# A change to a kernel

A Trainium2 kernel in raw Bass. Each change is traced through the code before it is run; then its result is given, and at the end why.

## The inputs

From the reference program:

~~~python
D_MODEL = 1024
BATCH = 1
SEQ = 1024
DEPTH = 1
ATT_HEADS = 16
ATT_HEAD_DIM = 64
KV_LATENT = 128
IDX_HEADS = 8
IDX_DIM = 64
TOPK_MAX = 256
Q_BLOCK = 128
REL_BUCKETS = 32
REL_MAX_DIST = 128
SSM_INNER = 2 * D_MODEL
SSM_HEAD_DIM = 64
SSM_HEADS = SSM_INNER // SSM_HEAD_DIM
SSM_GROUPS = 4
SSM_HEADS_PER_GROUP = SSM_HEADS // SSM_GROUPS
SSM_STATE = 128
SSM_CONV = 4
SSM_CHUNK = 128
SSM_XBC = SSM_INNER + 2 * SSM_GROUPS * SSM_STATE
FFN_DIM = 2816
FFN_CONV = 3
EPS = 1e-6
IN_SPLITS = (
    ATT_HEADS * ATT_HEAD_DIM,
    KV_LATENT,
    IDX_HEADS * IDX_DIM,
    IDX_DIM,
    IDX_HEADS,
    SSM_INNER,
    SSM_XBC,
    SSM_HEADS,
    D_MODEL,
    D_MODEL,
)
IN_COLS = sum(IN_SPLITS)
MEM_TOKENS = 256
ROPE_THETA = 10000.0
RMS_EPS = 1e-6
NEG_INF = -1e30
MLA_HEADS = 8
Q_LORA = 256
KV_LORA = 128
MLA_NOPE = 64
MLA_ROPE = 32
MLA_QK = MLA_NOPE + MLA_ROPE
MLA_V = 64
MLA_W = MLA_HEADS * MLA_V
DIFF_HEADS = 4
DIFF_D = 32
DIFF_V = 2 * DIFF_D
MEM_HEADS = 4
def setup_inputs(seed=0):
    out = dict(first_inputs(seed))
    for name, value in second_inputs(seed + 1).items():
        if name != "x":
            out[name + "_2"] = value
    return out
def setup_inputs(seed=0):
    import zlib
    import numpy as np
    out = dict(_drawn_inputs(seed))
    spreads = {}
    factors = {'kv_norm': 5.002,
     'conv_ssm_b': 6.474,
     'conv_ffn_b': 7.479,
     'norm_g_2': 8.0,
     'mla_q_norm_g_2': 8.0,
     'mla_kv_norm_g_2': 8.0,
     'mla_qn_g_2': 8.0,
     'mla_kn_g_2': 8.0,
     'diff_qn_g_2': 8.0,
     'diff_kn_g_2': 8.0,
     'diff_lambda_2': 3.97,
     'diff_subln_g_2': 8.0,
     'mem_norm_g_2': 8.0,
     'mem_qn_g_2': 8.0,
     'mem_kn_g_2': 8.0}
    for name, (base, spread) in spreads.items():
        noise = np.random.default_rng([zlib.crc32(name.encode()), seed]).standard_normal(out[name].shape)
        drawn = base * np.exp(spread * noise) if base else spread * noise
        out[name] = __import__('jax').numpy.asarray(drawn.astype(out[name].dtype))
    for name, factor in factors.items():
        out[name] = (out[name] * factor).astype(out[name].dtype)
    return out
~~~

## The kernel

This version passes the check below. Parts that the changes do not touch are left out, as marked.

~~~python
import math
from contextlib import ExitStack
import numpy as np
import concourse.bass as bass
from concourse import mybir
F32 = mybir.dt.float32
BF16 = mybir.dt.bfloat16
I32 = mybir.dt.int32
ALU = mybir.AluOpType
ACT = mybir.ActivationFunctionType
AX = mybir.AxisListType
P = 128
S = 1024
D = 1024
TT = S // P
KT = D // P
EPS = 1e-6
HEADS, HD = 16, 64
LAT = 128
IDXH = 8
TOPK = 256
INNER = 2048
SSMH = 32
GROUPS = 4
HPG = SSMH // GROUPS
CONV = 4
FFN = 2816
FT = FFN // P
XT = (INNER + 2 * GROUPS * 128) // P
O_Q, O_C, O_QI, O_KI, O_WI, O_Z, O_X, O_DT, O_GA, O_GS = (
    0, 1024, 1152, 1664, 1728, 1736, 3784, 6856, 6888, 7912)
BUCKETS, REL_MAX = 32, 128
MEMT = 256
MLAH, NOPE, ROPE, MQK = 8, 64, 32, 96
DH, DD = 8, 32
MEMH = 4
LAM0 = 0.8 - 0.6 * math.exp(-0.3 * 0)
THETA = 10000.0
BIG = 1e30
LOW, TAKEN, SPLIT = -3e38, -3.4e38, -3.2e38
Kf = 1024
W_SLOTS = 8
def bucket_table():
    n = np.maximum(255 - np.arange(384), 0)
    exact = BUCKETS // 2
    large = exact + (np.log(np.maximum(n, 1).astype(np.float32) / exact)
                     / math.log(REL_MAX / exact) * (BUCKETS - exact)).astype(np.int32)
    b = np.where(n < exact, n, np.minimum(large, BUCKETS - 1))
    out = (b[None, :] == np.arange(BUCKETS)[:, None]).astype(np.float32)
    out[BUCKETS - 1] -= 1.0
    return out
def hybrid_two_blocks(nc, t):
    ctx = ExitStack()
    with ctx:
        def sb(name, shape, dt=F32):
            return ctx.enter_context(nc.sbuf_tensor(name, shape, dt))
        def sem(name):
            return ctx.enter_context(nc.semaphore(name))
        arena = sb("arena", [P, 49 * Kf])
        def at(off, *shape):
            o, n = int(off * Kf), int(np.prod(shape))
            v = arena[:, o:o + n]
            if len(shape) == 2:
                v = v.rearrange("p (a b) -> p a b", b=shape[1])
            if len(shape) == 3:
                v = v.rearrange("p (a b c) -> p a b c", b=shape[1], c=shape[2])
            return v
        ident = sb("ident", [P, P])
        tri = sb("tri", [P, P])
        after = sb("after", [P, P])
# ... lines 71 to 74 left out
        cols = sb("cols", [P, 4, P])
# ... lines 76 to 90 left out
        ROWS = [("dt_bias", r_dtb), ("a_log", r_alog), ("d_skip", r_dskip),
# ... lines 92 to 94 left out
        COLS = [("conv_ssm_w", 0, 0, CONV * XT), ("conv_ssm_b", 0, 96, XT), ("norm_mix", 0, 120, KT),
# ... lines 96 to 98 left out
        COL_ROWS = [128, 88, 88, 44]
        N_CONSTS = len(COLS) + 4
        def dram(name, shape):
            return nc.dram_tensor(name, shape, F32, kind="Internal").ap()
# ... lines 103 to 108 left out
        psum = ctx.enter_context(nc.psum_tensor("psum", [P, 8, 512], F32))
# ... lines 110 to 114 left out
        tile_of, before = {}, {}
        def bank(name, n=1):
            b = turn[0] if turn[0] + n <= 8 else 0
            turn[0] = (b + n) % 8
            before[name] = owner[b:b + n]
            used[b] += 1
            owner[b:b + n] = [(b, used[b])] * n
            tile_of[name] = (b, used[b], n)
            return psum_of(name)
        def psum_of(name):
            b, _, n = tile_of[name]
            return psum[:, b, :] if n == 1 else psum[:, b:b + n, :].rearrange("p a b -> p (a b)")
        def full(name):
            return filled[tile_of[name][0]]
        def completed(name):
            return filled[tile_of[name][0]], tile_of[name][1]
        def empty(name):
            return evacuated[tile_of[name][0]]
        def written(name):
            return evacuated[tile_of[name][0]], tile_of[name][1] + 1
        def vacated(name, k=0):
            b, count = before[name][k]
            return evacuated[b], count + 1
        wslot_in = [sem(f"wslot_in{i}") for i in range(W_SLOTS)]
        weights, slot_count = {}, [0] * W_SLOTS
        order = []
        spent_by = {}
        def weight(name, pieces, gate=0):
            i = len(order) % W_SLOTS
            base = arena[:, (41 + i) * Kf:(42 + i) * Kf]
            slot_count[i] += 16 * len(pieces)
            weights[name] = (i, slot_count[i])
            order.append((name, [(base[:, 0:f * g].rearrange("p (a b) -> p a b", b=g)[:, :, lo:hi], src)
                                 for f, g, lo, hi, src in pieces], gate))
        def loaded(name):
            i, count = weights[name]
            return wslot_in[i], count
        def weight_at(name, n):
            base = arena[:, (41 + weights[name][0]) * Kf:(42 + weights[name][0]) * Kf]
            return base[:, 0:(Kf // n) * n].rearrange("p (a b) -> p a b", b=n)
        def kp(ap):
            return ap.rearrange("(k p) n -> p k n", p=P)
        w_in = kp(t["w_in"][0])
        w_in2 = kp(t["w_in_2"][0])
        def w_cols(name, w, k0, kn, lo, n, gate=0):
            weight(name, [(kn, n, 0, n, w[:, k0:k0 + kn, lo:lo + n])], gate)
        def w_wide(name, w, kn, lo, n, gate=0):
            for k in range(0, kn, 2):
                w_cols((name, k), w, k, 2, lo, n, gate)
        weight("ki", [(8, 128, 0, 64, w_in[:, :, O_KI:O_KI + 64]), (8, 128, 64, 128, w_in[:, :, O_KI:O_KI + 64])])
        for j in range(4):
            w_cols(("qi", j), w_in, 0, 8, O_QI + P * j, P)
# ... lines 167 to 185 left out
            w_wide(("o", c), w_o, 8, 512 * c, 512)
        w_up, w_dn = kp(t["w_ffn_up"][0]), kp(t["w_ffn_down"][0])
        for j in range(FT):
            w_cols(("up", j, 0), w_up, 0, 8, P * j, P)
            w_cols(("up", j, 1), w_up, 0, 8, FFN + P * j, P)
        w_mem = kp(t["w_mem_kv_2"][0])
        w_wide(("dn", 0), w_dn, FT, 0, 512)
        w_wide("mem", w_mem, 8, 0, 512)
        w_wide(("dn", 1), w_dn, FT, 512, 512)
        IN2 = [(0, 416), (416, 512), (928, 512), (1440, 512), (1952, 512)]
        for c, (lo, n) in enumerate(IN2):
            w_wide(("in2", c), w_in2, 8, lo, n)
# ... lines 198 to 204 left out
        squared = sem("squared")
# ... lines 206 to 235 left out
        resid = sem("resid")
        x1_out = sem("x1_out")
        silu_made = sem("silu_made")
        ffn_made = sem("ffn_made")
        mem_in = sem("mem_in")
        nf_in = sem("nf_in")
        x3_out = sem("x3_out")
        pos_in = sem("pos_in")
        pads = sem("pads")
        dn_spent = sem("dn_spent")
# ... lines 246 to 278 left out
        def rings(l_off, p_offs, pt_off):
            return ([at(l_off + n, S) for n in range(2)], [at(q, S) for q in p_offs],
                    [at(pt_off + n, S) for n in range(3)])
# ... lines 282 to 301 left out
        x1 = at(0, TT, D)
        hsE, junkE = at(16, 2, D), at(18, D)
        h2T = at(8, KT, S)
        uF = [[at(0, 2 + S), at(1.125, 2 + S)], [at(2.25, 2 + S), at(3.375, 2 + S)]]
        accF = [[at(4.5, S), at(5.5, S)], [at(6.5, S), at(38, S)]]
        actT = at(16, FT, S)
        memx, memT, memkv, kmT = at(8, 2, D), at(10, KT, MEMT), at(40, 2, 512), at(11.25, 2, MEMT)
        nfb = at(12, D)
        h3T = at(16, KT, S)
        hs3, junkG = at(38, 2, D), at(24, D)
# ... lines 312 to 324 left out
        def rings_of(g):
            return A1 if g < N1 else A2
        stat_col, stat_n, stat_at = {}, {}, {}
        squared_n = {}
        def chain(name, col, width, by_act=False):
            stat_n[name] = len(stat_n) + 1
            stat_at[name] = (col, width)
# ... lines 332 to 355 left out
        for n in range(TT + 2):
            sq_order += ([("x3", n)] if n < TT else []) + ([("h3", n - 2)] if n >= 2 else [])
        squared_n = {name: n + 1 for n, name in enumerate(sq_order)}
        def stat_of(name, k=None):
            col, width = stat_at[name]
            return stat[:, col:col + width] if k is None else stat[:, col + k:col + k + 1]
        def rooted(name):
            return rstd_ready, stat_n[name]
        def bc(ap, n, axis=2):
            shape = list(ap.shape)
            return ap.unsqueeze(axis).broadcast_to(shape[:axis] + [n] + shape[axis:])
        block = ctx.enter_context(nc.Block())
        def chunks(n):
            return [(lo, min(n, lo + 512)) for lo in range(0, n, 512)]
        def unit(ph, i, nk, q, k, v, **more):
            return dict(ph=ph, i=i, nk=nk, q=q, k=k, v=v, **more)
# ... lines 372 to 403 left out
        def last_group(u):
            return (u["nk"] - 1) // 4
        def end_phase(eng):
            eng.drain()
            eng.sem_inc(phase_done, 1)
        @block.tensor
        def _(pe):
            def mm(out, lhsT, rhs, start=True, stop=True):
                return pe.matmul(out, lhsT, rhs, start=start, stop=stop)
            def tr(out, src):
                n = src.shape[0]
                return pe.transpose(out, src, ident[0:n, 0:n])
            def four(name, blocks):
                out = bank(name)
                pe.wait_ge(*vacated(name))
                for n, src in enumerate(blocks):
                    last = tr(out[:, n * P:(n + 1) * P], src)
                last.then_inc(full(name), 1)
            def stationary_weights(name, wnames, xT, both=False):
                for wn in wnames:
                    pe.wait_ge(*loaded(wn))
                if both:
                    out2 = bank(name, 2)
                    pe.wait_ge(*vacated(name))
                    pe.wait_ge(*vacated(name, 1))
                for half in range(2):
                    if both:
                        out = out2[:, half * 512:half * 512 + 512]
                    else:
                        out = bank((*name, half))
                        pe.wait_ge(*vacated((*name, half)))
                    n = 0
                    for wn in wnames:
                        w = weight_at(wn, P)
                        for k in range(8):
                            last = mm(out, w[:, k, :], xT[:, n, half * 512:half * 512 + 512],
                                      n == 0, n == 8 * len(wnames) - 1)
                            n += 1
                    if not both:
                        last.then_inc(full((*name, half)), 1)
                if both:
                    last.then_inc(full(name), 1)
                for wn in wnames:
                    spent_by[wn] = name if both else (*name, 1)
            def token_rows(name, n, kn, xT):
                for k in range(0, kn, 2):
                    pe.wait_ge(*loaded((name, k)))
                ws = [weight_at((name, k), n) for k in range(0, kn, 2)]
                for tt in range(TT):
                    out = bank((*name, tt))
                    pe.wait_ge(*vacated((*name, tt)))
                    for k in range(kn):
                        last = mm(out[:, 0:n], xT[:, k, tt * P:(tt + 1) * P], ws[k // 2][:, k % 2, :],
                                  k == 0, k == kn - 1)
                    last.then_inc(full((*name, tt)), 1)
                for k in range(0, kn, 2):
                    spent_by[(name, k)] = (*name, TT - 1)
# ... lines 461 to 506 left out
            def norm_tiles(key, src, n0, tiles, before=None):
                for tt in tiles:
                    pe.wait_ge(scaled, n0 + tt + 1)
                    for half in range(2):
                        four((key, tt, half), [src[:, tt % 2, (4 * half + n) * P:(4 * half + n + 1) * P] for n in range(4)])
# ... lines 512 to 572 left out
            def att_transposed(i):
                pe.wait_ge(*written(("O", HEADS * i + HEADS - 1)))
                for half in range(2):
                    four(("aT", i, half), [att[:, 0, (4 * half + n) * P:(4 * half + n + 1) * P] for n in range(4)])
# ... lines 577 to 617 left out
            NG = TT * GROUPS
# ... lines 619 to 662 left out
                    norm_tiles("h2", hsE, TT, [tt - 2])
            for k in range(0, 8, 2):
                spent_by[(("o", 1), k)] = ("o", 1, TT - 1)
            for tt in range(TT):
                for half in range(2):
                    pe.wait_ge(*written(("h2", tt, half)))
            end_phase(pe)
            pe.wait_ge(phase_done, 4 * 6)
            for j in range(FT):
                stationary_weights(("ug", j), [("up", j, 0)], h2T, True)
                stationary_weights(("uv", j), [("up", j, 1)], h2T, True)
            end_phase(pe)
            pe.wait_ge(phase_done, 4 * 7)
            def memory():
                norm_tiles("mx", hs3, 2 * TT, range(2))
                for tt in range(2):
                    for half in range(2):
                        pe.wait_ge(*written(("mx", tt, half)))
                for k in range(0, 8, 2):
                    pe.wait_ge(*loaded(("mem", k)))
                ws = [weight_at(("mem", k), 512) for k in range(0, 8, 2)]
                for tt in range(2):
                    out = bank(("mem", tt))
                    pe.wait_ge(*vacated(("mem", tt)))
                    for k in range(KT):
                        last = mm(out, memT[:, k, tt * P:(tt + 1) * P], ws[k // 2][:, k % 2, :], k == 0, k == KT - 1)
                    last.then_inc(full(("mem", tt)), 1)
                for k in range(0, 8, 2):
                    spent_by[("mem", k)] = ("mem", 1)
                pe.wait_ge(sq_ready, 1)
                four(("kmT",), [memkv[:, n % 2, (n // 2) * P:(n // 2 + 1) * P] for n in range(4)])
            for c in range(2):
                outs = [bank(("dn", c, tt)) for tt in range(TT)]
                for tt in range(TT):
                    pe.wait_ge(*vacated(("dn", c, tt)))
                for k in range(FT):
                    if k % 2 == 0:
                        pe.wait_ge(*loaded((("dn", c), k)))
                    w = weight_at((("dn", c), k - k % 2), 512)
                    for tt in range(TT):
                        last = mm(outs[tt], actT[:, k, tt * P:(tt + 1) * P], w[:, k % 2, :], k == 0, k == FT - 1)
                        if k == FT - 1:
                            last.then_inc(full(("dn", c, tt)), 1)
                    if k == FT - 1:
                        spent_by[(("dn", c), k - 1)] = ("dn", c, TT - 1)
                    elif k % 2:
                        last.then_inc(dn_spent, 1)
                        spent_by[(("dn", c), k - 1)] = c * (FT // 2 - 1) + k // 2 + 1
                if c == 0:
                    memory()
            norm_tiles("h3", hs3, 2 * TT + 2, range(TT))
# ... lines 714 to 769 left out
        def _(sp):
            def row_ap(name):
                a = t[name][0] if len(t[name].shape) > 1 else t[name]
                return a.rearrange("(k p) -> k p", p=P) if len(a.shape) == 1 else a.rearrange("j (k p) -> (j k) p", p=P)
# ... lines 774 to 786 left out
            def relative_bias():
                sp.wait_ge(*written("bias"))
                src = bias_row[0:HEADS, :].unsqueeze(1).broadcast_to([HEADS, P, 384])
                sp.dma_start(bias_d, src).then_inc(bias_out, 16)
                sp.wait_ge(bias_out, 16)
                src = bass.AP(bias_d.tensor, P - 1, [[384 - 1, P], [P * 384, HEADS], [1, 256]])
                sp.dma_start(biasT, src).then_inc(bias_in, 16)
            def gate_rows():
                sp.wait_ge(phase_done, 4 * 3)
                for c in range(TT):
                    if c >= 2:
                        sp.wait_ge(gated, c - 1)
                    sp.dma_start(zc[c % 2], z_d[c * P:(c + 1) * P, :]).then_inc(z_in[c % 2], 16)
            def branch_inputs():
                sp.dma_start(hTd.rearrange("p k s -> p (k s)"), hT_d).then_inc(back_in[0], 16)
                sp.dma_start(attTd.rearrange("p k s -> p (k s)"), attT_d).then_inc(back_in[1], 16)
            def residual():
                sp.wait_ge(phase_done, 4 * 5)
                sp.dma_start(x1, t["x"][0].rearrange("(a p) n -> p a n", p=P)).then_inc(x_again, 16)
            def mla_weights():
                sp.wait_ge(phase_done, 4 * 8)
                sp.dma_start(wuq, kp(t["w_uq_2"][0])).then_inc(w_small_in, 16)
                sp.dma_start(wukv, t["w_ukv_2"][0]).then_inc(w_small_in, 16)
            ahead = {"w_uk": relative_bias, ("so", 0, 0): gate_rows, ("gs", 0): branch_inputs,
                     ("up", 0, 0): residual, (("o2", 0), 0): mla_weights}
            names = [name for name, _, _ in order]
            for n, (name, pieces, gate) in enumerate(order):
                if name in ahead:
                    ahead[name]()
                if n >= W_SLOTS:
                    last = spent_by[names[n - W_SLOTS]]
                    if isinstance(last, int):
                        sp.wait_ge(dn_spent, last)
                    else:
                        sp.wait_ge(*completed(last))
                if gate:
                    sp.wait_ge(phase_done, 4 * gate)
                for dst, src in pieces:
                    sp.dma_start(dst, src).then_inc(wslot_in[n % W_SLOTS], 16)
                if n == len(order) - 1:
                    sp.dma_start(xo.rearrange("p a n -> p (a n)"), x3_d).then_inc(back_in[3], 16)
            for tt in range(TT):
                sp.wait_ge(*written(("o2", 1, tt)))
                sp.dma_start(t["out"][0, tt * P:(tt + 1) * P, :], xo[:, tt, :]).then_inc(out_done, 16)
            sp.wait_ge(out_done, 16 * TT)
        @block.gpsimd
        def _(pool):
            def power(*names):
                for name in names:
                    pool.wait_ge(mean_ready, stat_n[name])
                    v = stat_of(name)
                    pool.tensor_tensor(out=v, in0=v, in1=neghalf[:, 0:1].broadcast_to(list(v.shape)),
                                       op=ALU.pow).then_inc(rstd_ready, 1)
            for m, value in ((ident, 0.0), (tri, 1.0), (after, 1.0), (ones, 1.0), (strip, 0.0), (future, 0.0),
                             (neghalf, -0.5)):
                pool.memset(m if m is future else m[:, :], value)
            pool.drain()
# ... lines 844 to 866 left out
            NG = TT * GROUPS
# ... lines 868 to 881 left out
            power(*[("h2", i) for i in range(TT)])
            end_phase(pool)
            pool.wait_ge(phase_done, 4 * 6)
            for pair in uF:
                for u in pair:
                    pool.memset(u[:, 0:2], 0.0)
            pool.drain()
            pool.sem_inc(pads, 1)
            end_phase(pool)
            pool.wait_ge(phase_done, 4 * 7)
            power(("mem", 0), ("mem", 1), "memk")
            for n in range(TT + 2):
                if n < TT:
                    power(("x3", n))
# ... lines 896 to 908 left out
        def _(act):
            def copy(out, name, src=None, func=ACT.Copy, scale=1.0):
                act.wait_ge(*completed(name))
                src = psum_of(name) if src is None else src
                act.activation(out, src, func, scale=scale).then_inc(empty(name), 1)
            def square_sum(name, src, junk, k=None):
                act.drain()
                ins = act.activation(junk, src, ACT.Square, accum_out=stat_of(name, k))
                return ins
            def scale_tile(name, key, src, buf, tt, first=False):
                if not first and tt >= 2:
                    act.wait_ge(*completed((key, tt - 2, 1)))
                act.wait_ge(*rooted(name))
                r = stat_of(name)
                act.activation(buf[:, tt % 2, :], src, ACT.Copy, scale=r).then_inc(scaled, 1)
# ... lines 924 to 1030 left out
            NG = TT * GROUPS
# ... lines 1032 to 1068 left out
            for n in range(TT + 1):
                if n < TT:
                    act.wait_ge(*written(("o", 1, n)))
                    square_sum(("h2", n), x1[:, n, :], junkE).then_inc(squared, 1)
                if n >= 1:
                    scale_tile(("h2", n - 1), "h2", x1[:, n - 1, :], hsE, n - 1)
            act.dma_start(x1_d, x1.rearrange("p a n -> p (a n)")).then_inc(x1_out, 16)
            act.wait_ge(x1_out, 16)
            end_phase(act)
            act.wait_ge(phase_done, 4 * 6)
            for j in range(FT + 1):
                if j < FT:
                    if j >= 2:
                        act.wait_ge(ffn_made, j - 1)
                    copy(uF[j % 2][0][:, 2:2 + S], ("ug", j))
                    copy(uF[j % 2][1][:, 2:2 + S], ("uv", j))
                if j >= 1:
                    act.wait_ge(ffn_made, j)
                    g = accF[0][(j - 1) % 2]
                    act.activation(g, g, ACT.Silu).then_inc(silu_made, 1)
            end_phase(act)
            act.wait_ge(phase_done, 4 * 7)
            act.dma_start(memx, t["mem_2"][0].rearrange("(a p) n -> p a n", p=P)).then_inc(mem_in, 16)
            act.dma_start(x1.rearrange("p a n -> p (a n)"), x1_d).then_inc(back_in[2], 16)
            nf = t["norm_final"]
            act.dma_start(nfb, bass.AP(nf.tensor, nf.offset, [[0, P], [1, D]])).then_inc(nf_in, 16)
            lv = t["diff_lambda_2"]
            act.dma_start(lamv, bass.AP(lv.tensor, lv.offset, [[0, P], [32, 4], [1, 32]])).then_inc(pos_in, 16)
            act.dma_start(pos_i, t["positions_2"][0].rearrange("(a p) -> p a", p=P),
                          allow_slow_non_contiguous=True).then_inc(pos_in, 16)
            act.wait_ge(mem_in, 16)
            for tt in range(2):
                square_sum(("mem", tt), memx[:, tt, :], hs3[:, tt, :]).then_inc(squared, 1)
            act.drain()
            for tt in range(2):
                scale_tile(("mem", tt), "mx", memx[:, tt, :], hs3, tt)
            for tt in range(2):
                copy(memkv[:, tt, :], ("mem", tt))
            copy(kmT.rearrange("p a b -> p (a b)"), ("kmT",))
            act.wait_ge(*completed(("dn", 1, TT - 1)))
            for n in range(TT + 3):
                if n < TT:
                    act.wait_ge(*written(("dn", 1, n)))
                    square_sum(("x3", n), x1[:, n, :], junkG).then_inc(squared, 1)
                if 2 <= n < TT + 2:
                    act.wait_ge(resid, n - 1)
                    square_sum(("h3", n - 2), x1[:, n - 2, :], junkG).then_inc(squared, 1)
                if n >= 3:
                    if n < 5:
# ... lines 1118 to 1176 left out
        def _(dve):
            def tt_(out, a, b, op):
                return dve.tensor_tensor(out=out, in0=a, in1=b, op=op)
            def stt(out, a, scalar, b, op0, op1):
                return dve.scalar_tensor_tensor(out=out, in0=a, scalar=scalar, in1=b, op0=op0, op1=op1)
            def mean(name, n):
                v = stat_of(name)
                dve.tensor_scalar(v, v, 1.0 / n, EPS, ALU.mult, ALU.add).then_inc(mean_ready, 1)
            def heads(ap, n):
                return ap.rearrange("p (h c) -> p h c", h=n)
            def with_gain(key, dst, m, col, tiles):
                for tt in tiles:
                    for half in range(2):
                        dve.wait_ge(*completed((key, tt, half)))
                        src = psum_of((key, tt, half)).rearrange("p (a b) -> p a b", b=P)
                        g = cols[:, m, col + 4 * half:col + 4 * half + 4]
                        tt_(dst[:, 4 * half:4 * half + 4, tt * P:(tt + 1) * P], src, bc(g, P), ALU.mult).then_inc(empty((key, tt, half)), 1)
# ... lines 1194 to 1341 left out
            NG = TT * GROUPS
# ... lines 1343 to 1356 left out
            def ssd_mix(n):
                c, g = n // GROUPS, n % GROUPS
                dve.wait_ge(*written(("sg", c, g)))
                m = heads(mix[n % 2], HPG)
                tail = m[:, :, P - 1:P].broadcast_to([P, HPG, 64])
                if c < TT - 1:
                    if n >= 2:
                        dve.wait_ge(*completed(("st", (n - 2) // GROUPS, (n - 2) % GROUPS)))
                    tt_(heads(xds[n % 2], HPG), heads(xdt[c % 2][:, g * 512:(g + 1) * 512], HPG), tail, ALU.mult)
                    dve.drain()
                tt_(m, m, bc(cbm[c % 2][:, g * P:(g + 1) * P], HPG, 1), ALU.mult).then_inc(mixed, 1)
# ... lines 1368 to 1423 left out
            def add_to(x, key, c, tt):
                part = x[:, tt, c * 512:(c + 1) * 512]
                dve.wait_ge(*completed((key, c, tt)))
                tt_(part, part, psum_of((key, c, tt)), ALU.add).then_inc(empty((key, c, tt)), 1)
# ... lines 1428 to 1430 left out
            for n in range(TT + 2):
                if n < TT:
                    add_to(x1, "o", 1, n)
                    dve.wait_ge(squared, squared_n[("h2", n)])
                    mean(("h2", n), D)
                if n >= 2:
                    with_gain("h2", h2T, 1, 16, [n - 2])
            end_phase(dve)
            dve.wait_ge(phase_done, 4 * 6)
            dve.wait_ge(pads, 2)
            def gate_times_value(j):
                dve.wait_ge(silu_made, j + 1)
                tt_(actT[:, j, :], accF[0][j % 2], accF[1][j % 2], ALU.mult)
            for j in range(FT):
                dve.wait_ge(*written(("ug", j)))
                dve.wait_ge(*written(("uv", j)))
                pair = [(accF[x][j % 2], uF[j % 2][x], FT * x + j) for x in range(2)]
                for a, u, ch in pair:
                    dve.tensor_scalar(a, u[:, 2:2 + S], cols[:, 3, ch:ch + 1], cols[:, 1, 44 + ch:45 + ch], ALU.mult, ALU.add)
                if j >= 1:
                    gate_times_value(j - 1)
                for m in (1, 0):
                    dve.drain()
                    for a, u, ch in pair:
                        ins = stt(a, u[:, m:m + S], cols[:, 2, 44 * m + ch:44 * m + ch + 1], a, ALU.mult, ALU.add)
                ins.then_inc(ffn_made, 1)
            dve.drain()
            gate_times_value(FT - 1)
            end_phase(dve)
            dve.wait_ge(phase_done, 4 * 7)
            for tt in range(2):
                dve.wait_ge(squared, squared_n[("mem", tt)])
                mean(("mem", tt), D)
            dve.wait_ge(back_in[2], 16)
            for tt in range(TT):
                add_to(x1, "dn", 0, tt)
            with_gain("mx", memT, 1, 32, range(2))
            dve.wait_ge(*written(("mem", 1)))
            km = memkv[:, :, 0:256].rearrange("p a (h c) -> p a h c", c=64)
            sq4 = dsq[:, 0:512].rearrange("p (a h c) -> p a h c", a=2, c=64)
# ... lines 1471 to 1480 left out
            for tt in range(2):
                ins = tt_(km[:, tt], km[:, tt], bc(r_mkn, 4, 1), ALU.mult)
            ins.then_inc(sq_ready, 1)
            for tt in range(TT):
                add_to(x1, "dn", 1, tt)
            dve.wait_ge(nf_in, 16)
            for n in range(TT + 2):
                if n < TT:
                    dve.wait_ge(squared, squared_n[("x3", n)])
                    mean(("x3", n), D)
                if 1 <= n < TT + 1:
# ... lines 1492 to 1544 left out
            def rotate(x, tt, n, tmp):
                c = cosb[:, tt, :].unsqueeze(1).unsqueeze(1).broadcast_to([P, n, 2, 16])
                s = sinb[:, tt, :].unsqueeze(1).unsqueeze(1).broadcast_to([P, n, 2, 16])
                tm = tmp[:, 0:n * 32].rearrange("p (h a c) -> p h a c", a=2, c=16)
                tt_(tm, x, s, ALU.mult)
                tt_(x, x, c, ALU.mult)
                dve.drain()
                tt_(x[:, :, 0, :], x[:, :, 0, :], tm[:, :, 1, :], ALU.subtract)
                return tt_(x[:, :, 1, :], x[:, :, 1, :], tm[:, :, 0, :], ALU.add)
# ... lines 1554 to 1634 left out
_INS = ["x", "rel_bias", "norm_mix", "w_in", "kv_norm", "w_uk", "w_uv", "conv_ssm_w", "conv_ssm_b", "dt_bias",
# ... lines 1636 to 1639 left out
def kernel(**inputs):
    import concourse.bacc as bacc
    from concourse.bass_utils import run_bass_kernel_spmd
    nc = bacc.Bacc("TRN2", target_bir_lowering=False, num_devices=1)
    arrays = {name: np.ascontiguousarray(inputs[name]) for name in _INS}
    arrays["buckets"] = bucket_table()
    t = {name: nc.dram_tensor(f"in_{name}", a.shape, mybir.dt.from_np(a.dtype), kind="ExternalInput").ap()
         for name, a in arrays.items()}
    t["out"] = nc.dram_tensor("out_0", (1, S, D), F32, kind="ExternalOutput").ap()
    hybrid_two_blocks(nc, t)
    r = run_bass_kernel_spmd(nc, [{f"in_{name}": a for name, a in arrays.items()}], core_ids=[0])
    return r.results[0]["out_0"]
~~~

## The check

Each version is built for the chip and then run in the instruction-level simulator with its race detector on. The run must end, and the outputs must be finite and agree with the reference within bounds. A version can fail by a data race, a semaphore race, a deadlock, NaN or inf, wrong values, a read of memory that it has not written, or a refusal by the build. The simulator fills memory that was never written with NaN and refuses most reads of bytes that still belong to an earlier tile.

## Change 1, to the kernel above

~~~diff
--- before.py
+++ after.py
@@ -6,6 +6,7 @@
 F32 = mybir.dt.float32
 BF16 = mybir.dt.bfloat16
 I32 = mybir.dt.int32
+F32R = mybir.dt.float32r
 ALU = mybir.AluOpType
 ACT = mybir.ActivationFunctionType
 AX = mybir.AxisListType
@@ -56,7 +57,14 @@
             return ctx.enter_context(nc.sbuf_tensor(name, shape, dt))
         def sem(name):
             return ctx.enter_context(nc.semaphore(name))
+        arena_at = -(-nc.sbuf_base // 32) * 32
         arena = sb("arena", [P, 49 * Kf])
+        rounded_tiles = {}
+        def rounded(off):
+            if off not in rounded_tiles:
+                rounded_tiles[off] = nc.alloc_sbuf_tensor_at(f"rounded{off}", [P, Kf], F32R,
+                                                             offset=arena_at + int(off * Kf) * 4)
+            return rounded_tiles[off][:, :]
         def at(off, *shape):
             o, n = int(off * Kf), int(np.prod(shape))
             v = arena[:, o:o + n]
@@ -136,31 +144,46 @@
             b, count = before[name][k]
             return evacuated[b], count + 1
         wslot_in = [sem(f"wslot_in{i}") for i in range(W_SLOTS)]
+        weights_split = sem("weights_split")
         weights, slot_count = {}, [0] * W_SLOTS
+        slot_user, next_slot = [None] * W_SLOTS, [0]
         order = []
+        split_order = []
         spent_by = {}
-        def weight(name, pieces, gate=0):
-            i = len(order) % W_SLOTS
+        def weight(name, pieces, gate=0, split=False):
+            n = 2 if split else 1
+            i = next_slot[0]
+            i = (i + i % n) % W_SLOTS
+            next_slot[0] = (i + n) % W_SLOTS
+            earlier = [u for u in dict.fromkeys(slot_user[i:i + n]) if u is not None]
+            slot_user[i:i + n] = [name] * n
             base = arena[:, (41 + i) * Kf:(42 + i) * Kf]
             slot_count[i] += 16 * len(pieces)
             weights[name] = (i, slot_count[i])
-            order.append((name, [(base[:, 0:f * g].rearrange("p (a b) -> p a b", b=g)[:, :, lo:hi], src)
-                                 for f, g, lo, hi, src in pieces], gate))
+            order.append((name, i, earlier, [(base[:, 0:f * g].rearrange("p (a b) -> p a b", b=g)[:, :, lo:hi], src)
+                                             for f, g, lo, hi, src in pieces], gate))
+            if split:
+                split_order.append(name)
         def loaded(name):
             i, count = weights[name]
             return wslot_in[i], count
         def weight_at(name, n):
             base = arena[:, (41 + weights[name][0]) * Kf:(42 + weights[name][0]) * Kf]
             return base[:, 0:(Kf // n) * n].rearrange("p (a b) -> p a b", b=n)
+        def split(name):
+            return weights_split, split_order.index(name) + 1
+        def parts_at(name, n):
+            i = weights[name][0]
+            return [rounded(41 + s).rearrange("p (a b) -> p a b", b=n) for s in (i + 1, i)]
         def kp(ap):
             return ap.rearrange("(k p) n -> p k n", p=P)
         w_in = kp(t["w_in"][0])
         w_in2 = kp(t["w_in_2"][0])
-        def w_cols(name, w, k0, kn, lo, n, gate=0):
-            weight(name, [(kn, n, 0, n, w[:, k0:k0 + kn, lo:lo + n])], gate)
-        def w_wide(name, w, kn, lo, n, gate=0):
+        def w_cols(name, w, k0, kn, lo, n, gate=0, split=False):
+            weight(name, [(kn, n, 0, n, w[:, k0:k0 + kn, lo:lo + n])], gate, split)
+        def w_wide(name, w, kn, lo, n, gate=0, split=False):
             for k in range(0, kn, 2):
-                w_cols((name, k), w, k, 2, lo, n, gate)
+                w_cols((name, k), w, k, 2, lo, n, gate, split)
         weight("ki", [(8, 128, 0, 64, w_in[:, :, O_KI:O_KI + 64]), (8, 128, 64, 128, w_in[:, :, O_KI:O_KI + 64])])
         for j in range(4):
             w_cols(("qi", j), w_in, 0, 8, O_QI + P * j, P)
@@ -186,12 +209,12 @@
             w_wide(("o", c), w_o, 8, 512 * c, 512)
         w_up, w_dn = kp(t["w_ffn_up"][0]), kp(t["w_ffn_down"][0])
         for j in range(FT):
-            w_cols(("up", j, 0), w_up, 0, 8, P * j, P)
-            w_cols(("up", j, 1), w_up, 0, 8, FFN + P * j, P)
+            w_cols(("up", j, 0), w_up, 0, 8, P * j, P, split=True)
+            w_cols(("up", j, 1), w_up, 0, 8, FFN + P * j, P, split=True)
         w_mem = kp(t["w_mem_kv_2"][0])
-        w_wide(("dn", 0), w_dn, FT, 0, 512)
+        w_wide(("dn", 0), w_dn, FT, 0, 512, split=True)
         w_wide("mem", w_mem, 8, 0, 512)
-        w_wide(("dn", 1), w_dn, FT, 512, 512)
+        w_wide(("dn", 1), w_dn, FT, 512, 512, split=True)
         IN2 = [(0, 416), (416, 512), (928, 512), (1440, 512), (1952, 512)]
         for c, (lo, n) in enumerate(IN2):
             w_wide(("in2", c), w_in2, 8, lo, n)
@@ -236,7 +259,8 @@
         resid = sem("resid")
         x1_out = sem("x1_out")
         silu_made = sem("silu_made")
-        ffn_made = sem("ffn_made")
+        high_made = sem("high_made")
+        parts_made = sem("parts_made")
         mem_in = sem("mem_in")
         nf_in = sem("nf_in")
         x3_out = sem("x3_out")
@@ -302,9 +326,11 @@
         x1 = at(0, TT, D)
         hsE, junkE = at(16, 2, D), at(18, D)
         h2T = at(8, KT, S)
-        uF = [[at(0, 2 + S), at(1.125, 2 + S)], [at(2.25, 2 + S), at(3.375, 2 + S)]]
-        accF = [[at(4.5, S), at(5.5, S)], [at(6.5, S), at(38, S)]]
+        h2hi, h2lo = [[rounded(off + k) for k in range(KT)] for off in (0, 8)]
+        accF = [at(38 + n, S) for n in range(2)]
         actT = at(16, FT, S)
+        act_parts = [[[rounded(off + n) for n in range(2)] for off in offs]
+                     for offs in ((12, 14), (8, 38))]
         memx, memT, memkv, kmT = at(8, 2, D), at(10, KT, MEMT), at(40, 2, 512), at(11.25, 2, MEMT)
         nfb = at(12, D)
         h3T = at(16, KT, S)
@@ -356,6 +382,14 @@
         for n in range(TT + 2):
             sq_order += ([("x3", n)] if n < TT else []) + ([("h3", n - 2)] if n >= 2 else [])
         squared_n = {name: n + 1 for n, name in enumerate(sq_order)}
+        part_order = [("h2", k) for k in range(KT)]
+        part_order += [("act", c, k) for c in range(2) for k in range(FT)]
+        def high(name):
+            return high_made, part_order.index(name) + 1
+        def parts(name):
+            return parts_made, part_order.index(name) + 1
+        def down_step(c, k):
+            return c * (FT - 1) + k + 1
         def stat_of(name, k=None):
             col, width = stat_at[name]
             return stat[:, col:col + width] if k is None else stat[:, col + k:col + k + 1]
@@ -445,6 +479,29 @@
                     last.then_inc(full(name), 1)
                 for wn in wnames:
                     spent_by[wn] = name if both else (*name, 1)
+            def three(out, whigh, wlow, xhigh, xlow, first, last):
+                mm(out, whigh, xlow, first, False)
+                mm(out, whigh, xhigh, False, False)
+                return mm(out, wlow, xhigh, False, last)
+            def stationary_parts(name, wnames, xhigh, xlow, key=None):
+                for wn in wnames:
+                    pe.wait_ge(*split(wn))
+                out2 = bank(name, 2)
+                pe.wait_ge(*vacated(name))
+                pe.wait_ge(*vacated(name, 1))
+                n = 0
+                for wn in wnames:
+                    wh, wl = parts_at(wn, P)
+                    for k in range(8):
+                        if key is not None:
+                            pe.wait_ge(*parts((key, n)))
+                        for lo in (0, 512):
+                            last = three(out2[:, lo:lo + 512], wh[:, k, :], wl[:, k, :], xhigh[n][:, lo:lo + 512],
+                                         xlow[n][:, lo:lo + 512], n == 0, n == 8 * len(wnames) - 1)
+                        n += 1
+                last.then_inc(full(name), 1)
+                for wn in wnames:
+                    spent_by[wn] = name
             def token_rows(name, n, kn, xT):
                 for k in range(0, kn, 2):
                     pe.wait_ge(*loaded((name, k)))
@@ -669,8 +726,8 @@
             end_phase(pe)
             pe.wait_ge(phase_done, 4 * 6)
             for j in range(FT):
-                stationary_weights(("ug", j), [("up", j, 0)], h2T, True)
-                stationary_weights(("uv", j), [("up", j, 1)], h2T, True)
+                stationary_parts(("ug", j), [("up", j, 0)], h2hi, h2lo, "h2" if j == 0 else None)
+                stationary_parts(("uv", j), [("up", j, 1)], h2hi, h2lo)
             end_phase(pe)
             pe.wait_ge(phase_done, 4 * 7)
             def memory():
@@ -697,17 +754,22 @@
                     pe.wait_ge(*vacated(("dn", c, tt)))
                 for k in range(FT):
                     if k % 2 == 0:
-                        pe.wait_ge(*loaded((("dn", c), k)))
-                    w = weight_at((("dn", c), k - k % 2), 512)
+                        pe.wait_ge(*split((("dn", c), k)))
+                    wh, wl = parts_at((("dn", c), k - k % 2), 512)
+                    ah, al = act_parts[c][k % 2]
+                    pe.wait_ge(*parts(("act", c, k)))
                     for tt in range(TT):
-                        last = mm(outs[tt], actT[:, k, tt * P:(tt + 1) * P], w[:, k % 2, :], k == 0, k == FT - 1)
+                        here = slice(tt * P, (tt + 1) * P)
+                        last = three(outs[tt], ah[:, here], al[:, here], wh[:, k % 2, :], wl[:, k % 2, :],
+                                     k == 0, k == FT - 1)
                         if k == FT - 1:
                             last.then_inc(full(("dn", c, tt)), 1)
                     if k == FT - 1:
                         spent_by[(("dn", c), k - 1)] = ("dn", c, TT - 1)
-                    elif k % 2:
+                    else:
                         last.then_inc(dn_spent, 1)
-                        spent_by[(("dn", c), k - 1)] = c * (FT // 2 - 1) + k // 2 + 1
+                        if k % 2:
+                            spent_by[(("dn", c), k - 1)] = down_step(c, k)
                 if c == 0:
                     memory()
             norm_tiles("h3", hs3, 2 * TT + 2, range(TT))
@@ -809,12 +871,11 @@
                 sp.dma_start(wukv, t["w_ukv_2"][0]).then_inc(w_small_in, 16)
             ahead = {"w_uk": relative_bias, ("so", 0, 0): gate_rows, ("gs", 0): branch_inputs,
                      ("up", 0, 0): residual, (("o2", 0), 0): mla_weights}
-            names = [name for name, _, _ in order]
-            for n, (name, pieces, gate) in enumerate(order):
+            for n, (name, slot, earlier, pieces, gate) in enumerate(order):
                 if name in ahead:
                     ahead[name]()
-                if n >= W_SLOTS:
-                    last = spent_by[names[n - W_SLOTS]]
+                for tile in earlier:
+                    last = spent_by[tile]
                     if isinstance(last, int):
                         sp.wait_ge(dn_spent, last)
                     else:
@@ -822,7 +883,7 @@
                 if gate:
                     sp.wait_ge(phase_done, 4 * gate)
                 for dst, src in pieces:
-                    sp.dma_start(dst, src).then_inc(wslot_in[n % W_SLOTS], 16)
+                    sp.dma_start(dst, src).then_inc(wslot_in[slot], 16)
                 if n == len(order) - 1:
                     sp.dma_start(xo.rearrange("p a n -> p (a n)"), x3_d).then_inc(back_in[3], 16)
             for tt in range(TT):
@@ -837,6 +898,15 @@
                     v = stat_of(name)
                     pool.tensor_tensor(out=v, in0=v, in1=neghalf[:, 0:1].broadcast_to(list(v.shape)),
                                        op=ALU.pow).then_inc(rstd_ready, 1)
+            def split_weights(*names):
+                for name in names:
+                    raw = weight_at(name, P)
+                    high_part, low_part = parts_at(name, P)
+                    pool.wait_ge(*loaded(name))
+                    pool.tensor_copy(high_part, raw)
+                    pool.drain()
+                    pool.tensor_tensor(out=low_part, in0=raw, in1=high_part.bitcast(F32),
+                                       op=ALU.subtract).then_inc(weights_split, 1)
             for m, value in ((ident, 0.0), (tri, 1.0), (after, 1.0), (ones, 1.0), (strip, 0.0), (future, 0.0),
                              (neghalf, -0.5)):
                 pool.memset(m if m is future else m[:, :], value)
@@ -882,14 +952,19 @@
             power(*[("h2", i) for i in range(TT)])
             end_phase(pool)
             pool.wait_ge(phase_done, 4 * 6)
-            for pair in uF:
-                for u in pair:
-                    pool.memset(u[:, 0:2], 0.0)
-            pool.drain()
-            pool.sem_inc(pads, 1)
+            for j in range(FT):
+                split_weights(("up", j, 0), ("up", j, 1))
             end_phase(pool)
             pool.wait_ge(phase_done, 4 * 7)
-            power(("mem", 0), ("mem", 1), "memk")
+            for k in range(0, FT, 2):
+                split_weights((("dn", 0), k))
+                if k == 8:
+                    power(("mem", 0), ("mem", 1))
+            for k in range(0, 8, 2):
+                split_weights((("dn", 1), k))
+            power("memk")
+            for k in range(8, FT, 2):
+                split_weights((("dn", 1), k))
             for n in range(TT + 2):
                 if n < TT:
                     power(("x3", n))
@@ -911,6 +986,8 @@
                 act.wait_ge(*completed(name))
                 src = psum_of(name) if src is None else src
                 act.activation(out, src, func, scale=scale).then_inc(empty(name), 1)
+            def high_part(out, src):
+                return act.activation(out, src, ACT.Copy).then_inc(high_made, 1)
             def square_sum(name, src, junk, k=None):
                 act.drain()
                 ins = act.activation(junk, src, ACT.Square, accum_out=stat_of(name, k))
@@ -1076,35 +1153,44 @@
             act.wait_ge(x1_out, 16)
             end_phase(act)
             act.wait_ge(phase_done, 4 * 6)
-            for j in range(FT + 1):
-                if j < FT:
-                    if j >= 2:
-                        act.wait_ge(ffn_made, j - 1)
-                    copy(uF[j % 2][0][:, 2:2 + S], ("ug", j))
-                    copy(uF[j % 2][1][:, 2:2 + S], ("uv", j))
-                if j >= 1:
-                    act.wait_ge(ffn_made, j)
-                    g = accF[0][(j - 1) % 2]
-                    act.activation(g, g, ACT.Silu).then_inc(silu_made, 1)
+            for k in range(KT):
+                high_part(h2hi[k], h2T[:, k, :])
+            for j in range(FT):
+                act.wait_ge(*written(("ug", j)))
+                g = actT[:, j, :]
+                act.activation(g, g, ACT.Silu).then_inc(silu_made, 1)
             end_phase(act)
             act.wait_ge(phase_done, 4 * 7)
             act.dma_start(memx, t["mem_2"][0].rearrange("(a p) n -> p a n", p=P)).then_inc(mem_in, 16)
             act.dma_start(x1.rearrange("p a n -> p (a n)"), x1_d).then_inc(back_in[2], 16)
+            for k in range(FT):
+                if k >= 2:
+                    act.wait_ge(dn_spent, down_step(0, k - 2))
+                high_part(act_parts[0][k % 2][0], actT[:, k, :])
+                if k == 3:
+                    act.wait_ge(mem_in, 16)
+                    for tt in range(2):
+                        square_sum(("mem", tt), memx[:, tt, :], hs3[:, tt, :]).then_inc(squared, 1)
+                    act.drain()
+                if k == 14:
+                    for tt in range(2):
+                        scale_tile(("mem", tt), "mx", memx[:, tt, :], hs3, tt)
+            act.wait_ge(*completed(("dn", 0, TT - 1)))
             nf = t["norm_final"]
             act.dma_start(nfb, bass.AP(nf.tensor, nf.offset, [[0, P], [1, D]])).then_inc(nf_in, 16)
             lv = t["diff_lambda_2"]
             act.dma_start(lamv, bass.AP(lv.tensor, lv.offset, [[0, P], [32, 4], [1, 32]])).then_inc(pos_in, 16)
             act.dma_start(pos_i, t["positions_2"][0].rearrange("(a p) -> p a", p=P),
                           allow_slow_non_contiguous=True).then_inc(pos_in, 16)
-            act.wait_ge(mem_in, 16)
-            for tt in range(2):
-                square_sum(("mem", tt), memx[:, tt, :], hs3[:, tt, :]).then_inc(squared, 1)
-            act.drain()
-            for tt in range(2):
-                scale_tile(("mem", tt), "mx", memx[:, tt, :], hs3, tt)
             for tt in range(2):
                 copy(memkv[:, tt, :], ("mem", tt))
-            copy(kmT.rearrange("p a b -> p (a b)"), ("kmT",))
+            act.drain()
+            for k in range(FT):
+                if k >= 2:
+                    act.wait_ge(dn_spent, down_step(1, k - 2))
+                high_part(act_parts[1][k % 2][0], actT[:, k, :])
+                if k == 1:
+                    copy(kmT.rearrange("p a b -> p (a b)"), ("kmT",))
             act.wait_ge(*completed(("dn", 1, TT - 1)))
             for n in range(TT + 3):
                 if n < TT:
@@ -1437,30 +1523,40 @@
                     with_gain("h2", h2T, 1, 16, [n - 2])
             end_phase(dve)
             dve.wait_ge(phase_done, 4 * 6)
-            dve.wait_ge(pads, 2)
+            def low_part(name, out, src, high_part):
+                dve.wait_ge(*high(name))
+                return tt_(out, src, high_part.bitcast(F32), ALU.subtract).then_inc(parts_made, 1)
+            for k in range(KT):
+                low_part(("h2", k), h2lo[k], h2T[:, k, :], h2hi[k])
             def gate_times_value(j):
                 dve.wait_ge(silu_made, j + 1)
-                tt_(actT[:, j, :], accF[0][j % 2], accF[1][j % 2], ALU.mult)
+                tt_(actT[:, j, :], actT[:, j, :], accF[j % 2], ALU.mult)
             for j in range(FT):
-                dve.wait_ge(*written(("ug", j)))
-                dve.wait_ge(*written(("uv", j)))
-                pair = [(accF[x][j % 2], uF[j % 2][x], FT * x + j) for x in range(2)]
-                for a, u, ch in pair:
-                    dve.tensor_scalar(a, u[:, 2:2 + S], cols[:, 3, ch:ch + 1], cols[:, 1, 44 + ch:45 + ch], ALU.mult, ALU.add)
-                if j >= 1:
-                    gate_times_value(j - 1)
-                for m in (1, 0):
+                pair = [(actT[:, j, :], ("ug", j), j), (accF[j % 2], ("uv", j), FT + j)]
+                for a, name, ch in pair:
+                    dve.wait_ge(*completed(name))
+                    u = psum_of(name)
+                    dve.tensor_scalar(a, u, cols[:, 3, ch:ch + 1], cols[:, 1, 44 + ch:45 + ch], ALU.mult, ALU.add)
                     dve.drain()
-                    for a, u, ch in pair:
-                        ins = stt(a, u[:, m:m + S], cols[:, 2, 44 * m + ch:44 * m + ch + 1], a, ALU.mult, ALU.add)
-                ins.then_inc(ffn_made, 1)
+                    if name[0] == "ug" and j >= 1:
+                        gate_times_value(j - 1)
+                    for m in (1, 0):
+                        if m == 0:
+                            dve.drain()
+                        ins = stt(a[:, 2 - m:S], u[:, 0:S - 2 + m], cols[:, 2, 44 * m + ch:44 * m + ch + 1], a[:, 2 - m:S],
+                                  ALU.mult, ALU.add)
+                    ins.then_inc(empty(name), 1)
             dve.drain()
             gate_times_value(FT - 1)
             end_phase(dve)
             dve.wait_ge(phase_done, 4 * 7)
-            for tt in range(2):
-                dve.wait_ge(squared, squared_n[("mem", tt)])
-                mean(("mem", tt), D)
+            for k in range(FT):
+                hi, lo = act_parts[0][k % 2]
+                low_part(("act", 0, k), lo, actT[:, k, :], hi)
+                if k == 5:
+                    for tt in range(2):
+                        dve.wait_ge(squared, squared_n[("mem", tt)])
+                        mean(("mem", tt), D)
             dve.wait_ge(back_in[2], 16)
             for tt in range(TT):
                 add_to(x1, "dn", 0, tt)
@@ -1481,6 +1577,9 @@
             for tt in range(2):
                 ins = tt_(km[:, tt], km[:, tt], bc(r_mkn, 4, 1), ALU.mult)
             ins.then_inc(sq_ready, 1)
+            for k in range(FT):
+                hi, lo = act_parts[1][k % 2]
+                low_part(("act", 1, k), lo, actT[:, k, :], hi)
             for tt in range(TT):
                 add_to(x1, "dn", 1, tt)
             dve.wait_ge(nf_in, 16)
~~~

### Trace

**Step 1. The hunks.**
- `F32R` is defined. `rounded(off)` places an F32R [P, 1024] tensor over the arena at `arena_at + off*4096`.
- `weight` takes `split`. A split tile takes an even-aligned pair of slots and records `earlier`. `parts_at` gives (slot i+1, slot i) as high and low.
- `up`, `dn 0` and `dn 1` become split. `mem` stays single.
- `ffn_made` goes; `high_made` and `parts_made` come.
- `uF` goes, `accF` is at 38 and 39, `h2hi` at 0..7, `h2lo` at 8..15. `act_parts` is at 12,13/14,15 for c=0 and 8,9/38,39 for c=1.
- PE: `three`, `stationary_parts`, and a `dn_spent` increment for every k but the last.
- SP waits on `earlier`. Pool splits weights. Act makes high parts and applies Silu in `actT`. DVE makes low parts and convolves straight from PSUM.

**Step 2. Does the aliased F32R tensor hit the arena's bytes?** `arena` is the next tensor after `arena_at` is computed, and that value is `sbuf_base` rounded up to 32. Each tile is 1024*4 = 4096 bytes, and `int(off*Kf)*4` is the same byte count as `at(off)`. The largest offset is 41+7 = 48, ending at 49 Kf. All are inside. The allocator's own alignment is not printed, so a small doubt stays there.

**Step 3. Slots.** For n=2, `i = (i + i % 2) % 8` gives 0, 2, 4 or 6, so `slot_user[i:i+2]` never wraps. A skipped odd slot keeps its user until its next owner. Singles use `i % 1 = 0`, as before. `slot_count` rises only for slot i, where the DMA increments `wslot_in[slot]`. A pair's raw load waits for the users of both slots, and Pool writes slot i+1 only after `loaded(name)`, so the high half is covered by the same wait.
After `up`: dn0[9], dn0[10], mem in two pairs, then dn1[0] over dn0[9], dn1[1] over dn0[10], dn1[2] and dn1[3] over the mem tiles, dn1[4] over dn1[0]. The first eight singles of `in2` each find one dn1 user, the later ones an earlier `in2` tile. Every key of `spent_by` needed there is set by the PE code.

**Step 4. Counts of `dn_spent`.** FT = 22. PE increments for k = 0..20, so 21 per c. `down_step(0,0)` = 1, `(0,20)` = 21, `(1,0)` = 22, `(1,20)` = 42. Tile k-1 with k = 1 is spent at 2. The last tile uses `("dn", c, 7)`. Counts agree.

**Step 5. Weight splitting on Pool.** `tensor_copy(high_part, raw)`, `drain`, then `low = raw - high` in place with `weights_split`. The Trainium skill (GPSIMD) warns that consecutive Pool instructions are no barrier; here the drain separates them and partitions match. Both views are [P, 8, 128] over the same contiguous bytes. PE reads `dn` as [P, 2, 512]; elementwise, same bytes. Split order is up(j,0), up(j,1), dn0 and dn1, matching `split_order`. Operands are in SBUF, legal for Pool.

**Step 6. h2 parts.** x1 occupies 0..7; Act saved it and waited `x1_out` before phase 6. Act writes `h2hi[k]`; DVE waits `high_made` 1..8, then writes `h2lo[k]` over `h2T[:, k]`. Act's read of that tile is finished. PE waits `parts` 1..8 in the first `ug` only; later stationary calls follow on the same engine.

**Step 7. Accumulation.** `three` starts on the first product only, per 512-column half, each its own bank. Stop comes on the third product of the last k. The result is WhXl + WhXh + WlXh; only the low-low term is dropped. Both operands of each matmul are F32R and written as F32R. In `dn`, `ah`/`al` are stationary and `wh`/`wl` moving, consistent.

**Step 8. Convolution.** The old form had `x[s-2+m]` with two zeros in front. New: m=1 gives `a[1:S] += u[0:S-1]`, m=0 gives `a[2:S] += u[0:S-2]`. Missing edge terms were zero. One tensor input is in PSUM, the other in SBUF, and output is SBUF. Drains stand between `tensor_scalar` and m=1, and between m=1 and m=0. The last `stt` increments `empty(name)`, after all earlier PSUM reads are drained.
Act waits `written(("ug", j))`, so `actT[j]` is whole before Silu.

**Step 9. Can the gate read stale or overwritten `accF`?** At j=1, `gate_times_value(0)` runs after the `ug` `tensor_scalar` and a drain, so `accF[0]` is complete. `accF[0]` is rewritten at j=2, after the drains of j=1. For j=21 the explicit drain precedes the gate. Silu j waits only on DVE work already issued, so no cycle. Closed.

**Step 10. Phase 7, c=0.** Act waits `down_step(0, k-2)` before rewriting a high tile; PE's read and the DVE read before it are then over. The low tile is rewritten after `high(name)`, which carries that order. High indexes are 8+k+1, and producer and consumer run in the same order.
memx is 8..9, memT 10..11, parts 12..15, hs3 38..39: disjoint. Is there a cycle through `power`? Pool waits after split k=8, whose load needs `dn_spent` 2. The mean follows DVE low 5, needing Act high 5, which needs `dn_spent` 4, which needs weights k=2 only. Act's squares at k=3 precede it. Act's scaling at k=14 needs that power, already free. No cycle.

**Step 11. Memory section and c=1.** nfb at 12 is loaded after `completed(("dn", 0, 7))`, so the last high tile is read out. PE's `mx` transposes need banks emptied by DVE `add_to`, whose `dn 0` is complete. Act's memkv copies wait for the mem matmul, so hs3 and memT are read before 8,9 and 38,39 are rewritten; memx was last read by Act itself, with a drain between.
Pool splits dn1 k=0..6; k=4,6 need the mem matmul, which needs nothing more from Pool. Then `memk` runs, DVE sets `sq_ready`, PE fills kmT, and Act copies it after high k=1, before the k=2 wait for 22. PE then starts `dn 1`. No cycle. kmT at 11.25 overlaps only dead memT. `dsq` has its place in left-out lines.

**Step 12. Removed waits.** `pads >= 2` guarded only `uF`'s zeros, gone with it. `ffn_made` guarded `uF` and `accF`; Silu now has `written`. Later `hs3` and `junkG` (24, over actT) still wait for `completed(("dn", 1, 7))`, by which time both part makers have finished.

**Step 13. Weighing.** No printed line yields a fault. The riskiest access is the write of Act's c=1 high tiles and DVE's low tiles over memx and hs3, closed by the `completed(("mem", tt))` waits in `copy` and by `high(name)`. What remains is the builder's view of overlapping F32R tensors and the left-out `dsq`. The forecast is a pass.

Verdict before the run: it passes the check (chance of passing: 82 in 100).

### Result

The version passed the check.

## Why change 1 passed

A near version failed with a data race:

~~~text
RaceCondition: Single-core race (core 0)
READ(arena) without proper synchronization with prior op WRITE(arena) which is DVE instruction #1616, but this READ is only synchronized with DVE instructions through #1615.
Prior Instruction I-20521 : DVE TensorScalarPtr out=[dt.float32@arena_set+38914:[[50176, 128], [1, 1022]]] in=[dt.float32@psum_set:[[4096, 128], [1, 1022]], dt.float32@cols_set+278:[[512, 128], [1, 1]], dt.float32@arena_set+38914:[[50176, 128], [1, 1022]]] op0=AluOpType.mult reverse0=False op1=AluOpType.add reverse1=False apply_transpose=False is_tensor_scalar_addr=False is_scalar_tensor_tensor=True is_tensor_tensor_scan=False negate_second_output=False  update:S[evacuated0]++1
[cut]
~~~

From that version to this one:

~~~diff
--- before.py
+++ after.py
@@ -1538,8 +1538,10 @@
                     u = psum_of(name)
                     dve.tensor_scalar(a, u, cols[:, 3, ch:ch + 1], cols[:, 1, 44 + ch:45 + ch], ALU.mult, ALU.add)
+                    dve.drain()
                     if name[0] == "ug" and j >= 1:
                         gate_times_value(j - 1)
                     for m in (1, 0):
-                        dve.drain()
+                        if m == 0:
+                            dve.drain()
                         ins = stt(a[:, 2 - m:S], u[:, 0:S - 2 + m], cols[:, 2, 44 * m + ch:44 * m + ch + 1], a[:, 2 - m:S],
                                   ALU.mult, ALU.add)
~~~

The easiest place to break was `gate_times_value(j - 1)`, which reads `accF[(j - 1) % 2]`. The last writer of that tile is the m=0 `stt` of `("uv", j - 1)`.

In the kernel before the change, Act waited for `ffn_made`, incremented by that last `stt`, before Silu. The DVE's `silu_made` wait therefore covered the write. Now Silu waits only for `written(("ug", j))`, which says nothing about `uv`. The new `dve.drain()` after `tensor_scalar`, ahead of the gate, supplies the order. The same drain also covers `tensor_scalar` before the m=1 `stt`, so only m=0 needs another.

The near version drained only after the gate. Its message names a prior `TensorScalarPtr` write at arena+38914 = 38*1024+2, 1022 long: the m=0 `stt` into `accF[0]`. The read was synchronized only through #1615, while the write is #1616. The reader is cut off; it is likely the gate at the next j.

The message asks only for "proper synchronization" between the DVE write and the later read. That a drain supplies it is shown by the repair that passed. The vector page also says same-engine order alone is not safe, but it measured that one intervening DVE op removed the stale read. The near version has such an op, so harm on a chip is unclear and not run.

The trace in hindsight. Step 9 decided it: "after the `ug` `tensor_scalar` and a drain, so `accF[0]` is complete". That is the very drain the near version lacked. Step 12 records that `ffn_made` guarded `accF`, but does not say that its path through `silu_made` had protected the gate's read. Step 13 ranks the phase 7 tile reuse as riskiest, and its waits do stand. The pass settles for the simulator the doubt of step 2 about the arena's base and that of step 11 about `dsq`, which rested on left-out lines.

To carry over. When a change narrows what another engine's wait covers, here from `ffn_made` to `written(("ug", j))`, list each DVE read that leaned on that path and find the drain, or another wait that covers the write, between the last DVE write and that read.
